# A change to a kernel

A Trainium2 kernel in raw Bass. Each change is traced through the code before it is run; then its result is given, and at the end why.

## The inputs

From the reference program:

~~~python
D_MODEL = 1024
BATCH = 1
SEQ = 512
DEPTH = 2
GRID_W = 64
CTX_LEN = 256
EPS = 1e-6
F_GROUPS = 4
F_GROUP_DIM = D_MODEL // 16
F_WIDTH = F_GROUPS * F_GROUP_DIM
M_HEADS = 4
M_HEAD_DIM = 3 * D_MODEL // 32
M_WIDTH = M_HEADS * M_HEAD_DIM
M_CHUNK = 64
K_CONV = 5
A_HEADS = 4
A_NOPE = 64
A_ROPE = 32
A_V = 3 * D_MODEL // 32
A_WIDTH = A_HEADS * A_V
Q_LORA = D_MODEL // 4
KV_LORA = D_MODEL // 8
Q_BLOCK = 128
ROPE_THETA = 10000.0
MLP_HIDDEN = 4 * D_MODEL
IN_WIDTHS = (F_WIDTH, M_WIDTH, M_WIDTH, M_WIDTH, M_WIDTH, 4 * M_HEADS, Q_LORA, KV_LORA, A_ROPE)
IN_WIDTH = F_WIDTH + 4 * M_WIDTH + 4 * M_HEADS + Q_LORA + KV_LORA + A_ROPE
MIX_WIDTH = F_WIDTH + M_WIDTH + A_WIDTH
HEAD_DIM = 64
A_Q_HEADS = 8
A_KV_HEADS = 2
B_GROUPS = ((128, 1), (512, 4), (2048, 16))
B_HEADS = 4
N_B = len(B_GROUPS)
D_FF = 4 * D_MODEL
A_Q_W = A_Q_HEADS * HEAD_DIM
A_KV_W = A_KV_HEADS * HEAD_DIM
B_W = B_HEADS * HEAD_DIM
IN_W = sum(IN_SIZES)
_drawn_inputs = setup_inputs
def setup_inputs(seed=0):
    out = dict(first_inputs(seed))
    for name, value in second_inputs(seed + 1).items():
        if name != "x":
            out[name + "_2"] = value
    return out
def setup_inputs(seed=0):
    import zlib
    import numpy as np
    out = dict(_drawn_inputs(seed))
    spreads = {}
    factors = {'g_norm1': 8.0,
     'g_norm2': 4.667,
     'g_mlstm': 8.0,
     'g_q_norm': 8.0,
     'g_kv_norm': 8.0,
     'g_final': 3.007,
     'g_mix_2': 4.308,
     'q_norm_a_2': 8.0,
     'k_norm_a_2': 8.0,
     'q_norm_b_2': 8.0,
     'k_norm_b_2': 8.0}
    for name, (base, spread) in spreads.items():
        noise = np.random.default_rng([zlib.crc32(name.encode()), seed]).standard_normal(out[name].shape)
        drawn = base * np.exp(spread * noise) if base else spread * noise
        out[name] = __import__('jax').numpy.asarray(drawn.astype(out[name].dtype))
    for name, factor in factors.items():
        out[name] = (out[name] * factor).astype(out[name].dtype)
    return out
~~~

## The kernel

This version passes the check below. Parts that the changes do not touch are left out, as marked.

~~~python
from contextlib import ExitStack, contextmanager
import concourse.bass as bass
from concourse import mybir
P = 128
D = 1024
KC = D // P
S = 512
C = 256
T_ALL = S + C
NT = S // P
NTC = T_ALL // P
SH, CH = S // 2 + 1, C // 2 + 1
EPS = 1e-6
MH, MD = 4, 96
# ... lines 15 to 37 left out
class Tally:
# ... lines 39 to 47 left out
    def next(self, key, k=1):
        self.count[key] = self.count.get(key, 0) + k
        return self._value(key)
    def now(self, key, more=0):
        return self._value(key) + more
# ... lines 53 to 72 left out
def program(nc, io, per_pass):
    with ExitStack() as ctx:
# ... lines 75 to 139 left out
        act_dve = sem("act_dve")
# ... lines 141 to 143 left out
        dve_pe = sem("dve_pe")
# ... lines 145 to 158 left out
        pv_done = sem("pv_done")
# ... lines 160 to 253 left out
        og = area(OG0, T_ALL, parts=MD)
# ... lines 255 to 536 left out
        def _(pe):
            t = Tally(pe, "pe", per_pass)
            pe.sem_inc(tile_used, 2)
            pe.sem_inc(mod_used, MOD_FIRST)
            pe.sem_inc(pv_done, 2)
            pe.sem_inc(st_used, 3)
            pe.sem_inc(dl_used, 3)
            pe.sem_inc(mla_used, 3)
            def barrier():
                pe.drain().then_inc(phase, 1)
                pe.wait_ge(phase, t.next(phase, 4))
                pe.sem_inc(phase_seen, 1)
            def take_pair(p):
                pe.wait_ge(pair_free[p], t.next(pair_free[p]))
            def pair_read(p):
                pe.wait_ge(pair_free[p], t.now(pair_free[p], 1))
# ... lines 553 to 627 left out
            def first_mod():
                pe.wait_ge(dve_pe, t.next(dve_pe))
# ... lines 630 to 648 left out
            def norm(n):
                pe.wait_ge(dve_pe, t.next(dve_pe))
# ... lines 651 to 708 left out
                    for c in range(2 if half == 0 else 0, 4):
                        feature_job(w, 4, P, c * P, P, 512, U, n, (4 * half + c + 1) % 3,
                                    tile_used if c == 3 else job_dve)
            def mlp(n, layer):
                mlp_group(n, layer, True)
                with t.loop(HID // GRP - 2, f"mlp{layer}"):
                    mlp_group(n, layer, False)
                mlp_group(n, layer, False)
            def fourier(n):
                w = tile()
                take_pair(0)
                take_pair(1)
                if n == S:
                    raw_first_jobs(w, (pp[0], pp[1]), S, False, tail_places(T_ALL), 2, (job_dve, tile_used))
                    t.next(h_ready, KC)
                else:
                    first_jobs(w, (pp[0], pp[1]), n, (job_act, tile_used))
                pair_read(0)
                pair_read(1)
                if n > S:
                    turn(2)
                pe.wait_ge(const_in["fourier"], t.next("fourier", 16))
                nt = n // P
                for i in range(nt):
                    tok = slice(i * P, (i + 1) * P)
                    plain_job(i % 2, [(pp[i % 2][:, c * 256:(c + 1) * 256], f_pf[:, c, tok], f_b, True, True)
                                      for c in range(2)], job_dve)
                pair_read(0)
                pair_read(1)
                for c in range(2):
                    cols = [slice(c * 256 + a * P, c * 256 + (a + 1) * P) for a in range(2)]
                    take_pair(c)
                    for a in range(2):
                        for i in range(NT):
                            mm = pe.matmul(pp[c][:, a * S:a * S + SH], f_v[:, i, cols[a]], f_c[:, a, i, :], start=(i == 0),
                                           stop=(i == NT - 1 and n == S), skip_group_check=True)
                        for i in range(2 if n > S else 0):
                            mm = pe.matmul(pp[c][:, a * S + SH:a * S + SH + CH], f_v[:, NT + i, cols[a]], f_cc[:, a, i, :],
                                           start=False, stop=(i == 1), skip_group_check=True)
                    mm.then_inc(job_act, 1)
                out_proj(2, P, n, 1, 8, 1024, fourier_wait)
            def mlstm(n):
                ctx_q = n > S
                barrier()
                w = tile()
                feature_job(w, KC, P, 0, 100, 228, H, T_ALL, 0, job_act)
                feature_job(w, KC, P, 100, P, 228, H, T_ALL, 1, tile_used)
                w = tile()
                feature_job(w, KC, P, 0, P, 256, H, T_ALL, 2, job_act)
                feature_job(w, KC, P, P, P, 256, H, T_ALL, 3, tile_used)
                pe.wait_ge(dve_pe, t.next(dve_pe))
                for p, src in ((0, gi), (1, ga)):
                    take_pair(p)
                    for i in range(NTC):
                        mm = pe.transpose(pp[p][:, i * 36:(i + 1) * 36], src[:, i * P:(i + 1) * P], ident[0:36, 0:36])
                    mm.then_inc(job_dve if p == 0 else job_act, 1)
                pair_read(3)
                for i, p in enumerate((2, 3, 0)):
                    take_pair(p)
                    for a in range(2):
                        for c in range(3):
                            at = 384 * a + P * c
                            mm = pe.transpose(pp[p][:, at:at + P], v_f[c][:, (2 * i + a) * P:(2 * i + a + 1) * P], ident[:])
                    mm.then_inc(job_act, 1)
                barrier()
                def project():
                    w = tile()
                    feature_job(w, KC, P, 0, MD, 192, H, n, 0, job_act)
                    feature_job(w, KC, P, MD, MD, 192, H, T_ALL, 1, tile_used)
                def turn_output(p):
                    pe.wait_ge(dve_pe, t.next(dve_pe))
                    if p == 1:
                        take_pair(1)
                    for i in range(n // P):
                        mm = pe.transpose(pp[p][0:MD, i * P:(i + 1) * P], hh0[:, i, :], ident[:])
                    mm.then_inc(job_dve, 1)
                project()
                for h in range(MH):
                    if h + 1 < MH:
                        project()
                    if 0 < h < MH - 1:
                        turn_output(2)
                    if h == MH - 1:
                        w = tile()
                        feature_job(w, KC, P, 0, P, 256, H, n, 0, job_act)
                        feature_job(w, KC, P, P, P, 256, H, n, 1, tile_used)
                    w = tile()
                    feature_job(w, KC, P, 0, MD, 96, H, n, 0, tile_used)
                    if h == MH - 1:
                        turn_output(2)
                    pe.wait_ge(dve_pe, t.next(dve_pe, 2))
                    def scores(j):
                        p = S_PAIR[j]
                        key = slice(258 + j * P, 258 + (j + 1) * P) if j < NT else slice((j - NT) * P, (j - NT + 1) * P)
                        parts = [(pp[p][:, 0:S], co[1][:, key], co[0][:, 258:258 + S], True, True)]
                        if j >= NT and ctx_q:
                            parts.append((pp[p][:, S:T_ALL], co[1][:, key], co[0][:, 0:C], True, True))
                        plain_job(p, parts, job_dve)
                    scores(0)
                    for j in range(NTC):
                        if j + 1 < NTC:
                            scores(j + 1)
                        if j == 0:
                            pe.wait_ge(num_free, t.next(num_free))
                        for d in range(2):
                            pe.wait_ge(weighted, t.next(weighted))
                            for lo, hi in spans(j, d, ctx_q)[0]:
                                for at in range(lo, hi, P):
                                    i = at // P
                                    col = i * 97 if i < NT else S + (i - NT) * 97
                                    first = j == i == 0 or j == i == NT
                                    mm = pe.matmul(pp[2 + d][:, col:col + 97], wgt[d][j % 2][:, at:at + P],
                                                   va[:, j, h, :], start=first, stop=j == NTC - 1,
                                                   skip_group_check=True)
                            if d == 1:
                                mm.then_inc(pv_done, 1)
                w = tile()
                feature_job(w, KC, P, 0, P, 256, H, T_ALL, 0, job_act)
                turn_output(1)
                pe.drain().then_inc(phase, 1)
                pe.wait_ge(num_free, t.now(num_free, 1))
                feature_job(w, KC, P, P, P, 256, H, T_ALL, 3, tile_used)
            def mla(n):
                pe.wait_ge(phase, t.next(phase, 4))
                pe.sem_inc(phase_seen, 1)
                chunk = [0, None]
                def out():
                    j = chunk[0]
                    chunk[0] += 1
                    if j % 4 == 0:
                        chunk[1] = tile()
                    feature_job(chunk[1], MH - 1, P, j % 4 * P, P, 512, U, n, 3 if j == 1 else 0,
                                tile_used if j % 4 == 3 else job_dve)
                pe.wait_ge(head_moved, t.next(head_moved, 96))
                pe.wait_ge(dve_pe, t.next(dve_pe, 2))
                plain_job(1, [(pp[1][:, a:b], ones[:], a_acc[:, a:b], True, True) for a, b in segments(n)], job_act)
                pair_read(0)
                plain_job(2, [(pp[2][:, a:b], ones[:], a_ks[:, a:b], True, True) for a, b in segments(T_ALL)], job_act)
                out()
                out()
                def queries(h, p):
                    plain_job(p, [(pp[p][:, a:b], a_hw[:, (2 * h + k) * P:(2 * h + k + 1) * P], a_cq[:, k, a:b],
                                   k == 0, k == 1) for k in range(2) for a, b in segments(n)], job_act)
                def keys(i, p):
                    at = 2 * MH * P + i * P
                    plain_job(p, [(pp[p][:, a:b], a_hw[:, at:at + P], a_ckv[:, a:b], True, True)
                                  for a, b in segments(T_ALL)], job_act)
                def values(i, p):
                    at = 2 * MH * P + MH * NOPE
                    plain_job(p, [(pp[p][:, a * S:a * S + MH * AV], a_ckv[:, (2 * i + a) * P:(2 * i + a + 1) * P],
                                   a_hw[:, at:at + MH * AV], True, True) for a in range(2)], job_act)
                def three(a, b):
                    return ((a[0], b[0]), (a[1], b[0]), (a[0], b[1]))
                def maxima(h, part):
                    if part == 0:
                        pe.wait_ge(mla_ready, t.next(mla_ready))
                    for i in range(2 * part, min(2 * part + 2, n // P)):
                        p = 2 + i % 2
                        take_pair(p)
                        for m, (q, k) in enumerate(three((q_hi[h], q_lo[h]), (k_hi[h], k_lo[h]))):
                            for a, b in ([(0, S), (S, T_ALL)] if i < NT else [(S, T_ALL)]):
# ... lines 870 to 894 left out
                pe.wait_ge(dve_pe, t.next(dve_pe))
                queries(0, 1)
                out()
                pe.wait_ge(dve_pe, t.next(dve_pe))
# ... lines 899 to 970 left out
            def gqa(layer):
# ... lines 972 to 1055 left out
                pe.wait_ge(max_done, t.now(max_done, 2))
# ... lines 1057 to 1072 left out
            def dilated():
# ... lines 1074 to 1152 left out
                for pr in range(2):
# ... lines 1154 to 1169 left out
                    if pr == 0:
                        pe.wait_ge(st_free, t.now(st_free, 2))
# ... lines 1172 to 1214 left out
            def gates():
# ... lines 1216 to 1221 left out
                pe.wait_ge(dve_pe, t.next(dve_pe))
# ... lines 1223 to 1257 left out
        def _(act):
            t = Tally(act, "act", per_pass)
            for p in range(4):
                act.sem_inc(pair_free[p], 1)
            act.sem_inc(st_probs, 2)
            act.sem_inc(st_exp, 2)
            def barrier():
                act.drain().then_inc(phase, 1)
                act.wait_ge(phase, t.next(phase, 4))
                act.sem_inc(phase_seen, 1)
            def finish(ins, *signals):
                ins.then_inc(own_act, 1)
                act.wait_ge(own_act, t.next(own_act))
                for s in signals:
                    act.sem_inc(s, 1)
# ... lines 1273 to 1278 left out
            def job(last=False, ahead=0):
                if last:
                    act.wait_ge(tile_used, t.now("split", 1 - ahead))
                else:
                    act.wait_ge(job_act, t.next(job_act))
            def rsqrt_mean(out, psum, width, p, to=act_dve):
# ... lines 1285 to 1293 left out
            def first_mod():
                act.dma_start(prm[:], io["prm"][0]).then_inc(const_in["prm"], 16)
                act.wait_ge(cv_in, 16)
                act.activation(cact[:], cvec, ACT.Exp, scale=-1.0).then_inc(act_dve, 1)
# ... lines 1298 to 1315 left out
            def square(j, n):
                act.wait_ge(x_done, t.next(x_done))
                act.wait_ge(sq_free, t.next(sq_free))
                act.activation(n_sq[j % 2][:, 0:n], x[:, j, 0:n], ACT.Square).then_inc(act_dve if j < KC - 1 else last_sq, 1)
            def shift_high(which):
                act.activation(shift[:, :, 0:2], mod[:, 24 * which:24 * which + 8, :], ACT.Copy).then_inc(act_dve, 1)
            def raw_square(j, n, p, double=False):
                act.wait_ge(x_done, t.next(x_done))
                act.sem_inc(pair_free[p], 1)
# ... lines 1325 to 1328 left out
            def raw_high(j, n, which, spread):
                for v, a, b, s in raw_pieces(u6_hi, h_hi, j, n, spread):
                    ins = act.activation(v, x[:, j, a:b], ACT.Copy, scale=gain[:, which, j, s:s + 1])
                ins.then_inc(act_dve, 1)
            def raw_norm(n, which, places, r, ring, first=None, early=None, double=False):
# ... lines 1334 to 1338 left out
                if double:
                    act.activation(n_r[:, 0:S], r[:, 0:S], ACT.Exp, scale=-1.0).then_inc(act_dve, 1)
                    act.activation(first_root, halves(r[:, 0:S]), ACT.Exp, scale=-0.5)
                    act.wait_ge(dve_act, t.next(dve_act))
                    act.activation(n_r[:, 0:S], n_r[:, 0:S], ACT.Ln, bias=eps[:, 0:1], scale=1.0 / D).then_inc(act_dve, 1)
                    act.wait_ge(dve_act, t.next(dve_act))
                act.activation(r[:, 0:n], r[:, 0:n], ACT.Exp, scale=-0.5).then_inc(act_dve, 1)
                if early:
                    early()
                for j in range(KC):
# ... lines 1349 to 1353 left out
                    else:
                        act.wait_ge(tile_used, t.now("split", 1))
# ... lines 1356 to 1358 left out
                    ins.then_inc(act_dve, 1)
            def norm(n, which):
# ... lines 1361 to 1365 left out
                act.activation(n_r[:, 0:n], n_r[:, 0:n], ACT.Exp, scale=-0.5).then_inc(act_dve, 1)
                for j in range(KC):
# ... lines 1368 to 1371 left out
                    ins.then_inc(act_dve, 1)
# ... lines 1373 to 1426 left out
            def fourier(n):
# ... lines 1428 to 1433 left out
                for c in range(2):
                    job()
                    act.activation(f_s[:, c, 0:k], pp[c][:, S:S + k], ACT.Copy).then_inc(act_dve, 1)
                    act.wait_ge(dve_act, t.next(dve_act))
                    act.activation(u_hi[:, c, 0:n], f_y[:, c, 0:n], ACT.Copy).then_inc(act_dve, 1)
                split()
            def mlstm(n):
                ctx_q = n > S
                nt = n // P
                barrier()
                split()
                job()
                finish(act.activation(gf, pp[0][64:100, 0:T_ALL], ACT.Copy))
                act.activation(ga, gf, ACT.Abs, bias=prm[0:36, PBF:PBF + 1])
                finish(act.activation(gx, gf, ACT.Identity, bias=prm[0:36, PBF:PBF + 1]))
                finish(act.activation(gi, pp[0][0:36, 0:T_ALL], ACT.Identity, bias=prm[0:36, PBI:PBI + 1]),
                       pair_free[0], act_dve)
                finish(act.activation(ga, ga, ACT.Exp, scale=-1.0))
                act.activation(ga, ga, ACT.Ln, bias=ones[0:36, 0:1]).then_inc(act_dve, 1)
                job(last=True)
                act.activation(v_f[0], pp[1][:, 0:T_ALL], ACT.Copy).then_inc(pair_free[1], 1)
                split()
                for c in range(1, 3):
                    job(last=c == 2)
                    act.activation(v_f[c], pp[c + 1][:, 0:T_ALL], ACT.Copy).then_inc(pair_free[c + 1], 1)
                job()
                act.activation(emc.rearrange("p a b -> p (a b)"), pp[1][:, 0:NTC * 36], ACT.Exp).then_inc(pair_free[1], 1)
                for i, p in enumerate((2, 3, 0)):
                    job()
                    src = pp[p][:, 0:T_ALL].rearrange("p (a b c) -> p a b c", a=2, c=MD)
                    act.activation(va[:, 2 * i:2 * i + 2, :, 0:MD], src, ACT.Copy).then_inc(pair_free[p], 1)
                barrier()
                def moved(a):
                    job(last=a == 1)
                    ins = act.activation(pad[a][:, 260:260 + S], pp[a][0:MD, 0:S], ACT.Copy)
                    if a or ctx_q:
                        ins = act.activation(pad[a][:, 2:2 + C], pp[a][0:MD, S:T_ALL], ACT.Copy)
                    finish(ins, pair_free[a], act_dve)
                def silu(a):
                    lo = 0 if a or ctx_q else 258
                    act.activation(ce[a][:, lo:770], co[a][:, lo:770], ACT.Sigmoid).then_inc(act_dve, 1)
                def gate_output():
                    act.activation(og[:, 0:n], og[:, 0:n], ACT.Sigmoid).then_inc(act_dve, 1)
                def normalise():
                    act.wait_ge(dve_act, t.next(dve_act))
                    act.activation(hsq[:, 0:nt, :], hh0[:, 0:nt, :], ACT.Square).then_inc(act_dve, 1)
                    act.wait_ge(dve_act, t.next(dve_act))
                    rsqrt_mean(c_rr[:, 0:nt], c_ss[:, 0:nt], MD, None)
                def output(h):
                    act.wait_ge(dve_act, t.next(dve_act))
                    act.activation(u_hi[0:MD, head_slot(h), 0:n], yf[:, 0:n], ACT.Copy).then_inc(act_dve, 1)
                def query_lora(c):
                    job(last=c == 1)
                    finish(act.activation(a_cq[:, c, 0:n], pp[c][:, 0:n], ACT.Copy), pair_free[c])
                def spread(h):
                    for d in range(2):
                        row = 32 * d + h
                        act.dma_start(negm_b[d], io["rows"][row:row + 1, :].to_broadcast([P, T_ALL])).then_inc(negm_in, 16)
                act.dma_start(io["rows"], g_negm).then_inc(negm_out, 16)
                act.wait_ge(negm_out, t.next(negm_out, 16))
                spread(0)
                split()
                moved(0)
                moved(1)
                for h in range(MH):
                    split()
# ... lines 1500 to 1507 stand in the diff
                    act.wait_ge(dve_act, t.next(dve_act))
                    silu(1)
# ... lines 1510 to 1521 stand in the diff
                        free = t.next(decay_free)
                        if j < NT or ctx_q:
                            act.wait_ge(pool_act, t.next(pool_act))
                        else:
                            act.wait_ge(decay_free, free)
                        for d in range(2):
                            row = 32 * d + h
                            for src, lo, hi in decay_parts(j, d, ctx_q):
                                ins = act.activation(dec[d][j % 2][:, lo:hi], src[:, lo:hi], ACT.Exp,
                                                     bias=ac[:, j, row:row + 1])
                            if j == NTC - 1 and d:
                                finish(ins, act_dve)
                            else:
                                ins.then_inc(act_dve, 1)
                        if j == (1 if h + 1 < MH else 0):
                            act.wait_ge(tile_used, t.now("split", 2))
                            finish(act.activation(og[:, 0:n], pp[0][0:MD, 0:n], ACT.Copy), pair_free[0])
                        if j == 2:
                            split()
                    if h + 1 < MH:
                        spread(h + 1)
                split()
                normalise()
                gate_output()
                exp_table()
                output(MH - 1)
            def mla(n, layer):
                barrier()
                act.dma_start(arena[:, ROPE0:ROPE0 + 2 * S], io["mrope"]).then_inc(const_in["mla"], 16)
                act.dma_start(a_hw, io["headw"][layer]).then_inc(head_w, 16)
                if layer == 1:
                    act.wait_ge(mod_folded, t.now(mod_folded, MOD_RING))
                    spread_conditioning(0, 2)
                for c in range(2):
                    act.activation(a_sq[:, c, 0:n], a_cq[:, c, 0:n], ACT.Square).then_inc(act_dve, 1)
                job()
                finish(act.activation(a_ckv, pp[0][:, 0:T_ALL], ACT.Copy))
                act.activation(a_ks, a_ckv, ACT.Square).then_inc(pair_free[0], 1)
                split()
                job()
                rsqrt_mean(a_r[:, 0:n], pp[1][:, 0:n], 256, 1)
                job()
                rsqrt_mean(a_ks, pp[2][:, 0:T_ALL], 128, 2)
                act.wait_ge(dve_act, t.next(dve_act))
                finish(act.activation(k_hi[0][64:96], a_kr[64:96, :], ACT.Copy), act_pool, key_rope_split)
                def queries(h):
                    job()
                    finish(act.activation(a_q[h % 2][:, 0:n], pp[1][:, 0:n], ACT.Copy), pair_free[1], act_dve)
                def keys(i):
                    job()
                    act.activation(k_hi[2 * i][0:64], pp[1][0:64, 0:T_ALL], ACT.Copy)
                    finish(act.activation(a_kn[i], pp[1][64:128, 0:T_ALL], ACT.Copy), act_dve)
                    act.activation(k_hi[2 * i + 1][0:64], a_kn[i], ACT.Copy).then_inc(act_dve, 1)
                def high_q(h):
                    act.wait_ge(dve_act, t.next(dve_act))
                    act.activation(q_hi[h][:, 0:n], a_q[h % 2][0:96, 0:n], ACT.Copy).then_inc(act_dve, 1)
                    t.next(dve_act)
                def values(i, p):
                    job()
                    src = pp[p][:].rearrange("p (a b) -> p a b", b=S)[:, :, 0:MH * AV]
                    act.activation(a_va[:, 2 * i:2 * i + 2, :, 0:AV], src.rearrange("p a (h d) -> p a h d", h=MH), ACT.Copy)\
                       .then_inc(pair_free[p], 1)
                def sums(h):
                    act.wait_ge(mla_used, t.now("mla_base") + NTC * (h + 1) + 3)
                    for i in range(3):
                        ins = act.activation(a_sum[32 * i:32 * i + 32, 0:n], pp[2 + h % 2][96:128, 0:n],
# ... lines 1588 to 1591 left out
                    ins.then_inc(act_dve, 1)
                def high(h):
                    act.wait_ge(dve_act, t.next(dve_act))
                    act.activation(u_hi[0:96, head_slot(h), 0:n], a_y[:, 0:n], ACT.Copy).then_inc(act_dve, 1)
# ... lines 1596 to 1655 left out
            def gqa():
# ... lines 1657 to 1662 left out
                def turned():
# ... lines 1664 to 1666 left out
                    act.activation(g_v[:, 0, :, 128:192], src[:, :, 64:128], ACT.Copy).then_inc(act_dve, 1)
# ... lines 1668 to 1683 left out
                def sums(j):
                    act.wait_ge(st_used, t.now("st_base") + 4 * (j + 1) + 3)
                    act.activation(g_sum[0:64, :], bank(4 + 2 * (j % 2))[64:128, :], ACT.Ln)
                    finish(act.activation(g_sum[64:128, :], bank(5 + 2 * (j % 2))[0:64, :], ACT.Ln))
                    act.activation(g_sum, g_sum, ACT.Exp, scale=-1.0).then_inc(act_dve, 1)
                def high(j):
                    act.wait_ge(dve_act, t.next(dve_act))
                    act.activation(u6_hi[:, j, :], g_y[j % 2], ACT.Copy).then_inc(act_dve, 1)
# ... lines 1692 to 1705 left out
            def dilated():
# ... lines 1707 to 1739 left out
                def sums():
                    act.wait_ge(dl_used, t.next(dl_used, 4) + 3)
                    act.activation(d_sum[0:64], halves(bank(6)[64:128, :]), ACT.Copy)
                    act.activation(d_sum[64:128], halves(bank(7)[0:64, :]), ACT.Copy).then_inc(act_dve, 1)
                def high(pr):
                    act.activation(halves(u6_hi[:, 4 + pr, :]), d_y[pr], ACT.Copy).then_inc(act_dve, 1)
                for pr in range(2):
                    project(0, ahead=pr == 0)
                    if pr == 0:
                        act.wait_ge(dve_act, t.next(dve_act))
                        act.activation(u6_hi[:, 3, :], g_y[1], ACT.Copy).then_inc(act_dve, 1)
# ... lines 1751 to 1781 left out
                    else:
                        split()
                        job(last=True)
                        act.wait_ge(rope_done, t.now(rope_done, 2))
# ... lines 1786 to 1798 left out
            def gates():
                for c in range(2):
                    act.activation(gate[0][:, c, :], gate[0][:, c, :], ACT.Sigmoid)
                for i in range(1, 8):
                    if i > 2:
                        split()
                    for c in range(2):
                        job(last=c == 1, ahead=1 if i == 1 else 0)
                        b = c if i == 1 else (2 * i + c + 2) % 4
                        finish(act.activation(gate[i // 4][:, 2 * (i % 4) + c, :], bank(b), ACT.Sigmoid), pair_free[b],
                               *([gates_in] if i == 7 and c else []))
                exp_table()
                for i in range(4):
                    split()
                    for c in range(2):
                        act.wait_ge(dve_act, t.next(dve_act))
                        act.activation(h_hi[:, 2 * i + c, 0:S], mx_f[2 * c], ACT.Copy).then_inc(act_dve, 1)
# ... lines 1816 to 1848 left out
        def _(dve):
            t = Tally(dve, "dve", per_pass)
            dve.sem_inc(w_lo_done, 2)
            dve.sem_inc(sq_free, 2)
            dve.sem_inc(decay_free, 2)
            dve.sem_inc(num_free, 1)
            dve.sem_inc(rope_done, 2)
            dve.sem_inc(max_done, 2)
            dve.sem_inc(st_free, 2)
            dve.sem_inc(dl_unit_free, 1)
            dve.sem_inc(dl_out_free, 1)
            dve.sem_inc(mod_folded, MOD_RING)
            def barrier():
                dve.drain().then_inc(phase, 1)
                dve.wait_ge(phase, t.next(phase, 4))
                dve.sem_inc(phase_seen, 1)
            def finish(ins, *signals):
                ins.then_inc(own_dve, 1)
                dve.wait_ge(own_dve, t.next(own_dve))
                for s in signals:
                    dve.sem_inc(s, 1)
# ... lines 1870 to 1876 left out
            def job(last=False):
                if last:
                    dve.wait_ge(tile_used, t.now("split", 1))
                else:
                    dve.wait_ge(job_dve, t.next(job_dve))
            def heard(k=1):
                dve.wait_ge(act_dve, t.next(act_dve, k))
            def shift_low(which):
                heard()
                dve.tensor_tensor(shift[:, :, 2:4], mod[:, 24 * which:24 * which + 8, :], shift32[:, :, 0:2], ALU.subtract)
            def raw_low(j, n, which, spread):
                heard()
# ... lines 1889 to 1918 left out
            def add_square(j, n):
                if j == KC - 1:
                    dve.sem_inc(sq_free, 1)
                    return
                heard()
# ... lines 1924 to 1927 left out
                finish(ins, sq_free, *([dve_pe] if j == KC - 2 else []))
# ... lines 1929 to 1936 left out
            def late_fold(ti, slot):
                dve.wait_ge(late_in[slot], t.next(late_in[slot], 16))
                dve.sem_inc(phase_seen, 1)
# ... lines 1940 to 1946 left out
            def row_fold(s, vectors):
                dve.wait_ge(mod_in[s], t.next(mod_in[s], 16))
                dve.sem_inc(phase_seen, 1)
# ... lines 1950 to 1964 left out
            def first_mod():
                heard()
                finish(dve.tensor_scalar(cact[:], cact[:], 1.0, None, ALU.add))
                finish(dve.reciprocal(cact[:], cact[:]))
                finish(dve.tensor_tensor(cact[:], cact[:], cvec, ALU.mult), dve_pe, cact_done)
                dve.wait_ge(x_in, 16)
                dve.sem_inc(x_done, KC)
# ... lines 1972 to 2001 left out
            def raw_norm(n, which, r, ring, first=None, double=False):
                split()
                if double:
                    heard()
                    finish(dve.tensor_tensor(n_r[:, 0:S], pp[2][:, S:2 * S], n_r[:, 0:S], ALU.mult), dve_act)
                    heard()
                    finish(dve.tensor_tensor(r[:, 0:S], r[:, 0:S], n_r[:, 0:S], ALU.add), dve_act)
                heard()
# ... lines 2010 to 2038 left out
            def norm(n, which):
                heard()
                chunks(n, which, n_r, n_t, None)
            def chunks(n, which, r, ring, first):
                def scaled(j):
                    if j >= 4:
                        dve.wait_ge(h_ready, t.now(h_ready) - (KC - j + 3))
# ... lines 2046 to 2049 left out
                def low(j):
                    heard()
# ... lines 2052 to 2109 left out
            def fourier(n):
# ... lines 2111 to 2118 left out
                for c in range(2):
                    heard()
# ... lines 2121 to 2126 left out
                    heard()
# ... lines 2128 to 2130 left out
            def mlstm(n):
# ... lines 2132 to 2139 left out
                heard(2)
# ... lines 2141 to 2153 left out
                finish(dve.tensor_scalar(gf, gf, -1.0, None, ALU.mult))
                for src, dst in ((gp, gi), (gb, ga), (gf, g_negm)):
                    dve.tensor_copy(dst[F, S:T_ALL], src[F, 0:C])
                    dve.tensor_copy(dst[F, 0:S], src[F, C:T_ALL])
                    dve.tensor_copy(dst[B_, S:T_ALL], src[B_, 0:C][:, ::-1])
                    ins = dve.tensor_copy(dst[B_, 0:S], src[B_, C:T_ALL][:, ::-1])
                ins.then_inc(dve_pe, 1)
                job()
                dve.tensor_copy(ac.rearrange("p a b -> p (a b)"), pp[0][:, 0:NTC * 36]).then_inc(pair_free[0], 1)
                barrier()
                if n > S:
                    late_fold(16, 0)
                dve.wait_ge(pool_dve, t.next(pool_dve))
                def normalise(h):
                    groups = [(0, NT, 0)] + ([(NT, NTC, S)] if ctx_q else [])
                    for d in range(2):
                        row = 32 * d + h
                        out = (hh0, hh1)[d]
                        def num(lo, hi, at):
                            return pp[2 + d][:, at:at + (hi - lo) * 97].rearrange("p (a b) -> p a b", b=97)
                        for lo, hi, at in groups:
                            ins = dve.tensor_copy(c_den[:, lo:hi], num(lo, hi, at)[:, :, 96])
                        finish(ins)
                        finish(dve.tensor_tensor(c_mx[:, 0:nt], c_den[:, 0:nt], emc[:, 0:nt, row], ALU.max))
                        finish(dve.scalar_tensor_tensor(c_mx[:, 0:nt], c_den[:, 0:nt], -1.0, c_mx[:, 0:nt],
                                                        ALU.mult, ALU.max))
                        finish(dve.reciprocal(c_rd[d][:, 0:nt], c_mx[:, 0:nt]))
                        for lo, hi, at in groups:
                            ins = dve.tensor_tensor(out[:, lo:hi, :], num(lo, hi, at)[:, :, 0:96],
                                                    c_rd[d][:, lo:hi].unsqueeze(2).to_broadcast([P, hi - lo, MD]),
                                                    ALU.mult)
                    finish(ins, *([num_free] if h == MH - 1 else []))
                    finish(dve.tensor_tensor(hh0[:, 0:nt, :], hh0[:, 0:nt, :], hh1[:, 0:nt, :], ALU.add), dve_act)
                    heard()
                    finish(dve.tensor_reduce(c_ss[:, 0:nt], hsq[:, 0:nt, :], AX.X, ALU.add), dve_act)
                    heard()
                    dve.tensor_tensor(hh0[:, 0:nt, :], hh0[:, 0:nt, :],
                                      c_rr[:, 0:nt].unsqueeze(2).to_broadcast([P, nt, MD]), ALU.mult).then_inc(dve_pe, 1)
                def output(h):
                    p, free = (1, pair_free[1]) if h == MH - 1 else (2, num_free)
                    job()
                    finish(dve.scalar_tensor_tensor(yf[:, 0:n], pp[p][0:MD, 0:n], prm[0:MD, PGM + h:PGM + h + 1],
                                                    og[:, 0:n], ALU.mult, ALU.mult), free, dve_act)
                    heard()
                    at = head_slot(h)
                    finish(dve.tensor_tensor(u_lo[0:MD, at, 0:n], yf[:, 0:n], U32[0:MD, at, 0:n], ALU.subtract),
                           *([dve_pe] if h == MH - 1 else [head_split] if h == 0 else []))
                def convolve(h, a):
                    lo = 0 if a or ctx_q else 258
                    out = co[a][:, lo:770]
                    for k in range(5):
                        w = prm[0:MD, PCONV + (a * MH + h) * 5 + k:PCONV + (a * MH + h) * 5 + k + 1]
                        if k == 0:
                            ins = dve.tensor_scalar(out, pad[a][:, lo:770], w, None, ALU.mult)
                        else:
                            ins = dve.scalar_tensor_tensor(out, pad[a][:, lo + k:770 + k], w, out, ALU.mult, ALU.add)
                        finish(ins, *([dve_act] if k == 4 else []))
                def silu(a):
                    heard()
                    lo = 0 if a or ctx_q else 258
                    finish(dve.scalar_tensor_tensor(co[a][:, lo:770], co[a][:, lo:770], MD ** -0.5 if a == 0 else 1.0,
                                                    ce[a][:, lo:770], ALU.mult, ALU.mult),
                           dve_pe, *([dve_act, dve_pool] if a else []))
                split()
                if n > S:
                    late_fold(17, 1)
                heard(2)
# ... lines 2221 to 2237 stand in the diff
                    elif n > S:
                        late_fold(18, 1)
                        late_fold(19, 0)
                    for j in range(NTC):
                        job()
                        dve.wait_ge(pv_done, t.next(pv_done))
                        for d in range(2):
                            cols, _ = spans(j, d, ctx_q)
                            heard()
                            for lo, hi in cols:
                                ins = dve.tensor_tensor(wgt[d][j % 2][:, lo:hi], pp[S_PAIR[j]][:, lo:hi],
                                                        dec[d][j % 2][:, lo:hi], ALU.mult)
                            if d == 0:
                                ins.then_inc(weighted, 1)
                            else:
                                finish(ins, weighted, pair_free[S_PAIR[j]], decay_free)
                        if j == (2 if h < MH - 1 else 1):
                            split()
                dve.wait_ge(pv_done, t.now(pv_done, 2))
                normalise(MH - 1)
                split()
                heard()
                output(MH - 1)
            def mla(n):
                barrier()
                heard(2)
                dve.tensor_tensor(a_acc[:, 0:n], a_sq[:, 0, 0:n], a_sq[:, 1, 0:n], ALU.add).then_inc(dve_pe, 1)
                R, X = slice(64, 96), slice(96, 128)
                job(last=True)
                dve.wait_ge(const_in["mla"], t.next("mla", 16))
                dve.tensor_copy(a_kr[R, S:T_ALL], pp[3][R, S:T_ALL])
                dve.tensor_tensor(a_t1[R, :], pp[3][R, 0:S], a_cos[R, :], ALU.mult)
                finish(dve.tensor_tensor(a_t2[R, :], pp[3][X, 0:S], a_sin[X, :], ALU.mult), pair_free[3])
                finish(dve.tensor_tensor(a_kr[R, 0:S], a_t1[R, :], a_t2[R, :], ALU.add), dve_act)
                heard()
                for c in range(2):
                    ins = dve.scalar_tensor_tensor(a_cq[:, c, 0:n], a_cq[:, c, 0:n], prm[:, PGQ + c:PGQ + c + 1],
                                                   a_r[:, 0:n], ALU.mult, ALU.mult)
                ins.then_inc(dve_pe, 1)
                heard()
                finish(dve.scalar_tensor_tensor(a_ckv, a_ckv, prm[:, PGKV:PGKV + 1], a_ks, ALU.mult, ALU.mult), dve_pe)
                def queries(h):
                    heard()
                    q = a_q[h % 2]
                    dve.tensor_tensor(a_t1[R, :], q[R, 0:S], a_cos[R, :], ALU.mult)
                    finish(dve.tensor_tensor(a_t2[R, :], q[X, 0:S], a_sin[X, :], ALU.mult))
                    finish(dve.tensor_tensor(q[R, 0:S], a_t1[R, :], a_t2[R, :], ALU.add), dve_act)
                def low_q(h):
                    heard()
                    finish(dve.tensor_tensor(q_lo[h][:, 0:n], a_q[h % 2][0:96, 0:n], q_32[h][:, 0:n], ALU.subtract),
                           dve_act, *([mla_ready] if h else []))
                def keys(i):
                    heard()
                    finish(dve.tensor_tensor(k_lo[2 * i][0:64], pp[1][0:64, 0:T_ALL], k_32[2 * i][0:64], ALU.subtract),
                           pair_free[1])
                    heard()
                    finish(dve.tensor_tensor(k_lo[2 * i + 1][0:64], a_kn[i], k_32[2 * i + 1][0:64], ALU.subtract))
                    if i == 0:
                        dve.wait_ge(pool_dve, t.next(pool_dve))
                        dve.sem_inc(mla_ready, 1)
                def maxima(h, part):
                    for i in range(2 * part, min(2 * part + 2, n // P)):
                        dve.wait_ge(mla_scores, t.next(mla_scores))
                        lo = 0 if i < NT else S
                        dve.tensor_reduce(a_mx[:, i, h:h + 1], pp[2 + i % 2][:, lo:T_ALL], AX.X, ALU.max)\
                           .then_inc(pair_free[2 + i % 2], 1)
                def out(j):
# ... lines 2305 to 2347 left out
                for h in range(MH):
                    if h == MH - 1:
                        split()
                    heard()
# ... lines 2352 to 2355 left out
                    heard()
# ... lines 2357 to 2369 left out
            def bank_rope(tm, i, qs, qc, root, hi, lo, source, back):
# ... lines 2371 to 2374 left out
                heard()
# ... lines 2376 to 2378 left out
            def gqa(layer):
# ... lines 2380 to 2401 left out
                heard()
# ... lines 2403 to 2413 left out
                def scaled(j):
                    heard()
# ... lines 2416 to 2419 left out
                def low(j):
                    heard()
# ... lines 2422 to 2435 left out
            def dilated():
# ... lines 2437 to 2470 left out
                def scaled(pr):
                    heard()
# ... lines 2473 to 2476 left out
                def low(pr):
                    heard()
                    finish(dve.tensor_tensor(halves(u6_lo[:, 4 + pr, :]), d_y[pr], halves(U632[:, 4 + pr, :]), ALU.subtract),
                           *([dve_pe] if pr else []))
# ... lines 2481 to 2522 left out
            def gates():
# ... lines 2524 to 2527 left out
                for i in range(4):
                    split()
                    for c in range(2):
# ... lines 2531 to 2536 left out
                        heard()
# ... lines 2538 to 2566 left out
        def _(pool):
            t = Tally(pool, "pool", per_pass)
            pool.sem_inc(hid_full, 2)
            pool.sem_inc(hid_lo, 2)
            def barrier():
                pool.drain().then_inc(phase, 1)
                pool.wait_ge(phase, t.next(phase, 4))
                pool.sem_inc(phase_seen, 1)
            def add_squares(n, double=False):
                for j in range(KC - 1):
# ... lines 2577 to 2581 left out
                    pool.sem_inc(sq_free, 1)
                pool.sem_inc(acc_ready, 1)
                pool.sem_inc(sq_free, 1)
# ... lines 2585 to 2619 left out
            def mla():
# ... lines 2621 to 2627 left out
                pool.sem_inc(key_rope_split, 1)
                pool.sem_inc(pool_dve, 1)
# ... lines 2630 to 2866 left out
~~~

## The check

Each version is built for the chip and then run in the instruction-level simulator with its race detector on. The run must end, and the outputs must be finite and agree with the reference within bounds. A version can fail by a data race, a semaphore race, a deadlock, NaN or inf, wrong values, a read of memory that it has not written, or a refusal by the build. The simulator fills memory that was never written with NaN and refuses most reads of bytes that still belong to an earlier tile. The race detector takes semaphore waits and drains, with what follows from them, as order. Queue order serves between TensorE's matmuls and transposes, except in the row-tile case below; on another engine it does not order a compute instruction's write after an earlier compute instruction's read, whatever the distance. It also counts as data races, when nothing orders them, two engines on one PSUM bank and 32-partition quadrant, reads included; two matmuls from different row tiles of one tiling mode into one bank and quadrant; and two Pool instructions in which different Q7 cores both read or both write the same 16 partitions, the cores being counted from each operand's start partition. A wait on an engine's compute instruction covers its earlier compute instructions. Most reads of SBUF or PSUM bytes last written under another tensor's name are refused, padding included.

## Change 1, to the kernel above

~~~diff
--- before.py
+++ after.py
@@ -1500,8 +1500,6 @@
                     act.wait_ge(dve_act, t.next(dve_act))
                     if h + 1 == MH:
                         query_lora(0)
-                    if h:
-                        normalise()
                     if h + 1 < MH:
                         moved(0)
                     silu(0)
@@ -1510,12 +1508,14 @@
                     if h + 1 == MH:
                         query_lora(1)
                     if h:
-                        gate_output()
+                        act.activation(og[:, 0:n], og[:, 0:n], ACT.Sigmoid)
                     exp_table()
                     if h + 1 < MH:
                         moved(1)
                     act.wait_ge(dve_act, t.next(dve_act))
                     if h:
+                        normalise()
+                        act.sem_inc(act_dve, 1)
                         output(h - 1)
                     act.wait_ge(negm_in, t.next(negm_in, 32))
                     for j in range(NTC):
@@ -2221,17 +2221,16 @@
                 for h in range(MH):
                     convolve(h, 0)
                     split()
-                    if h:
-                        dve.wait_ge(pv_done, t.now(pv_done, 2))
-                        normalise(h - 1)
                     convolve(h, 1)
                     if h + 1 < MH:
                         heard()
                     silu(0)
                     silu(1)
+                    if h + 1 < MH:
+                        heard()
                     if h:
-                        heard()
-                    if h + 1 < MH:
+                        dve.wait_ge(pv_done, t.now(pv_done, 2))
+                        normalise(h - 1)
                         heard()
                     if h:
                         output(h - 1)
~~~

### Trace

1. The hunks, in order.
- ACT, first hunk: `normalise()` leaves its place between `query_lora(0)` and `moved(0)`. It touches `hsq`, `hh0`, `c_ss`, `c_rr`, dve_act and act_dve.
- ACT, second hunk: `gate_output()` becomes a bare Sigmoid on `og` with no increment. `normalise()` and `act.sem_inc(act_dve, 1)` now stand after the dve_act wait and before `output(h - 1)`.
- DVE hunk: the `pv_done` wait and `normalise(h - 1)` move from between the two convolutions to after `silu(1)` and the moved(1) `heard()`. One `heard()` follows them. They touch PSUM pairs 2 and 3, `hh0`, `hh1`, dve_act and dve_pe. The PE block has no hunk.

2. Do the dve_act counts still pair? For h = 1, DVE gives convolve 0, convolve 1, silu(1), sum, reduce, then output's `yf`. ACT waits before silu(0), before silu(1), after moved(1), twice in `normalise`, once in `output`. That is six against six in the same order, and h = 3 gives the same six. For h = 0 it is three and three. No fault here.

3. Do the act_dve counts pair? ACT at h = 1 gives moved(0), silu(0), silu(1), moved(1), Square, rsqrt, the bare increment, then output's copy. DVE hears moved(0), silu(0), silu(1), moved(1), twice in `normalise`, once after it, once in `output`: eight and eight. At h = 3 both moved entries drop out, leaving six and six. Counts agree.

4. Is the Sigmoid on `og` ordered before DVE reads `og` in `output`? It precedes Square on ACT, and DVE hears Square's `.then_inc(act_dve, 1)`. A wait on an engine's compute instruction covers its earlier compute instructions, so this access is closed.

5. Can the bare `act.sem_inc(act_dve, 1)` overtake the increment of `rsqrt_mean`? The Trainium skill's PSUM page says that a sequencer instruction waits only for dispatch of earlier work. If `rsqrt_mean` ends in an attached increment, DVE's `heard()` before the `c_rr` multiply could be met by the bare increment. If it ends in `finish`, the order holds. Its body is left out (lines 1285 to 1293), so this stays possible only.

6. Who consumes dve_pe? The last multiply of `normalise` on `hh0` carries `.then_inc(dve_pe, 1)`. `silu(0)` and `silu(1)` each give one too. PE at 0 < h < 3 runs `turn_output(2)`, whose first line is `pe.wait_ge(dve_pe, t.next(dve_pe))`. After the gate job it runs `pe.wait_ge(dve_pe, t.next(dve_pe, 2))`.

7. Values at h = 1, with dve_pe at B after h = 0's silus. Before the change DVE gave B+1 from `normalise(0)`, and B+2 and B+3 from the silus. Now silu(0) gives B+1, silu(1) gives B+2 and `normalise(0)` gives B+3. The untouched `turn_output(2)` still waits for B+1, so silu(0) meets it. The later wait for B+3 comes after the transposes.

8. Does anything else hold the transposes back? At h = 1 PE runs `project()` for head 2, then `turn_output(2)`. Inside it, `take_pair` is called only for p == 1, so pair 2 has no wait of its own. `project()` depends on pairs 0 and 1, freed by ACT's moved calls of h = 0. None of these follows `normalise(0)`. The transposes read `hh0[:, i, :]` and write `pp[2][0:MD, ...]`.

9. What does DVE do meanwhile? After silu(0) it still has silu(1), the moved(1) `heard()`, and then `normalise(0)`. That reads `num(...)` from `pp[2 + d]` and writes `hh0` three times. PE's transposes are therefore unordered against the `hh0` writes. They also write pair 2, whose numerators DVE is still to read, in the same banks and quadrants. The DVE pv_done wait does not cover these transposes.

10. At h = 2 the pattern repeats. At h = 3 `turn_output(2)` stands after the gate job and still waits for one count, again silu(0)'s. The tail `turn_output(1)` is aligned, since all three counts have been taken by then.

11. Could it hang instead? The transposes' job_dve increment is met by `output`'s `job()` in the old order, and B+3 does arrive before `scores(0)`. PE does not need `normalise` in order to proceed, and DVE needs only the completed PV work and ACT. No cycle appears in the printed lines.

12. Weighing: the dve_pe reordering follows on every schedule from printed lines and leaves `hh0` and pair 2 unordered between PE and DVE. Wrong or stale values would be its consequence. The bare increment of step 5 is a possible semaphore race and ranks second. The forecast is a data race at h = 1.

Verdict before the run: it fails with a data race (chance of passing: 3 in 100).

### Result

The version failed with a data race.

~~~text
PsumBankConflict: PSUM bank conflict (core 0): DVE READ(pair2) and the earlier PE WRITE(pair2) both use PSUM bank 4, partitions 0-31, and nothing orders them: the earlier instruction is PE instruction #964 and engine DVE is only synchronized with PE instructions through #960.
Prior Instruction I-1660 :  PE Matmult out=[dt.float32@pair2_set+384:[[1024, 96], [1, 128]]] in=[dt.float32@ident_set:[[128, 128], [1, 128]], dt.float32@arena_set+12296:[[15360, 128], [1, 96]]] start_tensor_calc=True stop_tensor_calc=True is_transpose=True tile_size=(128, 128) tile_position=(0, 0) 
Current Instruction I-17079 : DVE TensorCopy wait:S[pv_done]>=8 out=[dt.float32@small_set+32:[[80, 128], [1, 4]]] in=[dt.float32@pair2_set+96:[[1024, 128], [97, 4]]] 
~~~

## Trying a fix

Steps 7 to 10 found it: PE #964 is a `turn_output(2)` transpose, the DVE TensorCopy with `pv_done>=8` reads pair 2 for `c_den` at h = 1. The transposes must take the third `dve_pe` count. Step 5's bare increment is likely a second race, so it goes too.

~~~diff
--- before.py
+++ after.py
@@ -787,6 +787,4 @@
                     if h + 1 < MH:
                         project()
-                    if 0 < h < MH - 1:
-                        turn_output(2)
                     if h == MH - 1:
                         w = tile()
@@ -795,7 +793,7 @@
                     w = tile()
                     feature_job(w, KC, P, 0, MD, 96, H, n, 0, tile_used)
-                    if h == MH - 1:
+                    pe.wait_ge(dve_pe, t.next(dve_pe, 2))
+                    if h:
                         turn_output(2)
-                    pe.wait_ge(dve_pe, t.next(dve_pe, 2))
                     def scores(j):
                         p = S_PAIR[j]
@@ -1516,5 +1514,4 @@
                     if h:
                         normalise()
-                        act.sem_inc(act_dve, 1)
                         output(h - 1)
                     act.wait_ge(negm_in, t.next(negm_in, 32))
@@ -2232,5 +2229,4 @@
                         dve.wait_ge(pv_done, t.now(pv_done, 2))
                         normalise(h - 1)
-                        heard()
                     if h:
                         output(h - 1)
~~~

PE now takes two counts for the silus, then the third from the last multiply of `normalise`, before it transposes; that covers DVE's reads of pairs 2 and 3. The transposes still precede `scores(0)`, so `job_dve` keeps its order, and `act_dve` loses one increment and one wait per head. The remaining risk is storage: `hsq` or the Pool's scratch, declared in left-out lines, may share bytes whose lifetimes the move now overlaps. A pass is likelier than not. Chance of passing: 70 in 100.

The patched version passed the check.

The run confirms that the patch cures the fault, and by the code it is the PE edit that does so; the patched version was not run on a chip. The hunks that drop the bare increment and its `heard()` rest on a guess at the left-out `rsqrt_mean`, and no run tested them alone. "One increment and one wait per head" is false for h = 0, where neither stood. At h = 1 and 2 the transposes now follow the gate job, and the moved normalisation stays.

## Why change 1 failed

The deciding rule is in the code: a semaphore count does not say who gave it. In the passing kernel the awaited count came from the last multiply of `normalise(h - 1)`, which ran before both silus, so it followed every read of the numerators.

A chip would be harmed too. The transposes can overwrite numerators or read unfinished `hh0`, and the Trainium skill's PSUM page says that two engines on one bank and 32-partition quadrant at the same time raise `PSUM_COLLISION`, and that colliding reads mostly get wrong data. This was not run on a chip.

The trace in hindsight. Step 7 decided it, and step 9 named both the PSUM and the `hh0` hazards. The first result confirms the pair 2 hazard at h = 1. The `hh0` race, h = 2 and h = 3 are not named by its message.

Step 8 is false in "freed by ACT's moved calls of h = 0": after those calls pair 0 also took the gate job, freed by the `og` copy, and the score jobs' pairs were freed later by DVE's `pair_free[S_PAIR[j]]`. All of these still precede `normalise(0)`, so the conclusion stands.

Step 11 is false in "PE does not need `normalise` in order to proceed": by step 7 the wait for B+3 before `scores(0)` is met only by the last multiply of `normalise(0)`. PE needs no `normalise` only up to that wait. `normalise(0)` itself waits only for head 0's PV work and for ACT, so the absence of a cycle there still holds.

Step 5 rested on the left-out body of `rsqrt_mean` and stays open. The patched version has neither the bare increment nor its `heard()`, so that doubt no longer applies to it.

To carry over. When a block that increments a shared semaphore moves past other increments of it, recount at each untouched wait which instruction supplies the awaited value, and check that the waiter's reads and writes still follow the accesses of that block with which they conflict.
